# A change to a kernel

A Trainium2 kernel in Tile. Each change is traced through the code before it is run; then its result is given, and at the end why.

## The inputs

From the reference program:

~~~python
D_MODEL = 1024
BATCH = 1
SEQ = 512
DEPTH = 1
CHUNK = 64
QBLK = 128
EPS = 1e-6
REC_HEADS = 4
REC_DK = 128
REC_DV = 128
REC_W = REC_HEADS * REC_DV
ATT_HEADS = 8
ATT_DH = 64
ATT_W = ATT_HEADS * ATT_DH
IDX_HEADS = 8
IDX_DIM = 64
TOPK_MAX = 256
NUM_BUCKETS = 32
MAX_DISTANCE = 128
N_GROUPS = 4
EXPERTS_PER_GROUP = 4
N_EXPERTS = N_GROUPS * EXPERTS_PER_GROUP
TOP_K_EXPERTS = 2
D_EXPERT = 512
MIX_W = REC_W + ATT_W
IN_SIZES = (REC_HEADS * REC_DK,
            REC_HEADS * REC_DK,
            REC_W,
            REC_W,
            ATT_W, ATT_W, ATT_W,
            IDX_HEADS * IDX_DIM,
            IDX_DIM,
            IDX_HEADS)
D_IN = int(sum(IN_SIZES))
IN_OFFSETS = tuple(int(o) for o in np.cumsum(IN_SIZES)[:-1])
kernel_name = 'hymba_hgrn2_dsa_hmoe_block'
_drawn_inputs = setup_inputs
def setup_inputs(seed: int = 0) -> dict:
    key = jax.random.key(seed)
    ks = jax.random.split(key, 24)
    f32 = jnp.float32
    def nrm(k, shape, s):
        return jax.random.normal(k, shape, f32) * s
    D = D_MODEL
    return {
        'x': nrm(ks[0], (BATCH, SEQ, D), 1.0),
        'c': nrm(ks[1], (BATCH, D), 1.0),
        'w_ada': nrm(ks[2], (DEPTH, D, 6 * D), 0.5 * D ** -0.5),
        'b_ada': nrm(ks[3], (DEPTH, 6 * D), 0.02),
        'norm1_g': 1.0 + nrm(ks[4], (DEPTH, D), 0.02),
        'norm2_g': 1.0 + nrm(ks[5], (DEPTH, D), 0.02),
        'w_in': nrm(ks[6], (DEPTH, D, D_IN), D ** -0.5),
        'lb_logits': nrm(ks[7], (DEPTH + 1, REC_HEADS * REC_DK), 0.5),
        'rec_out_g': 1.0 + nrm(ks[8], (DEPTH, REC_W), 0.02),
        'q_norm_g': 1.0 + nrm(ks[9], (DEPTH, ATT_DH), 0.02),
        'k_norm_g': 1.0 + nrm(ks[10], (DEPTH, ATT_DH), 0.02),
        'idx_k_norm_g': 1.0 + nrm(ks[11], (DEPTH, IDX_DIM), 0.02),
        'idx_k_norm_b': nrm(ks[12], (DEPTH, IDX_DIM), 0.02),
        'attn_out_g': 1.0 + nrm(ks[13], (DEPTH, ATT_W), 0.02),
        'rel_bias': nrm(ks[14], (NUM_BUCKETS, ATT_HEADS), 0.5),
        'w_out': nrm(ks[15], (DEPTH, MIX_W, D), MIX_W ** -0.5),
        'w_rg': nrm(ks[16], (DEPTH, D, N_GROUPS), D ** -0.5),
        'b_rg': nrm(ks[17], (DEPTH, N_GROUPS), 0.01),
        'w_re': nrm(ks[18], (DEPTH, D, N_EXPERTS), D ** -0.5),
        'b_re': nrm(ks[19], (DEPTH, N_EXPERTS), 0.01),
        'w1': nrm(ks[20], (DEPTH, N_EXPERTS, D, D_EXPERT), D ** -0.5),
        'w3': nrm(ks[21], (DEPTH, N_EXPERTS, D, D_EXPERT), D ** -0.5),
        'w2': nrm(ks[22], (DEPTH, N_EXPERTS, D_EXPERT, D), D_EXPERT ** -0.5),
    }
def setup_inputs(seed=0):
    import zlib
    import numpy as np
    out = dict(_drawn_inputs(seed))
    spreads = {}
    factors = {'norm1_g': 3.739,
     'norm2_g': 5.973,
     'lb_logits': 6.725,
     'rec_out_g': 8.0,
     'q_norm_g': 8.0,
     'k_norm_g': 8.0,
     'idx_k_norm_g': 5.014,
     'idx_k_norm_b': 5.299,
     'attn_out_g': 8.0,
     'b_rg': 8.0,
     'b_re': 8.0}
    for name, (base, spread) in spreads.items():
        noise = np.random.default_rng([zlib.crc32(name.encode()), seed]).standard_normal(out[name].shape)
        drawn = base * np.exp(spread * noise) if base else spread * noise
        out[name] = __import__('jax').numpy.asarray(drawn.astype(out[name].dtype))
    for name, factor in factors.items():
        out[name] = (out[name] * factor).astype(out[name].dtype)
    return out
~~~

## The kernel

This version passes the check below. Parts that the changes do not touch are left out, as marked.

~~~python
from contextlib import ExitStack
import numpy as np
import concourse.bass as bass
import concourse.tile as tile
from concourse import mybir
from concourse._compat import with_exitstack
F32 = mybir.dt.float32
F32R = mybir.dt.float32r
BF16 = mybir.dt.bfloat16
I32 = mybir.dt.int32
U32 = mybir.dt.uint32
AF = mybir.ActivationFunctionType
OP = mybir.AluOpType
PSUM = bass.MemoryType.PSUM
DRAM = bass.MemoryType.DRAM
T, D, P = 512, 1024, 128
KT = D // P
EPS = 1e-6
BIG = 1e30
MARK = -3e38
LOW = -1e38
AHEAD, WPB, RING, DDB, MWB = 2, 3, 4, 5, 12
TMP = {"nl": 3, "pt": 4, "sq": 2, "zs": 2}
TAIL = "r0 r1 k0 q0 v0 r2 k1 q1 v1 r3 k2 q2 v2 k3 q3 v3"
YACT = True
PUMP = 8
HSTAG = 0
MARGIN = 0
REC_FIRST = False
TOPK_REST = 1400
ADA_WAY = "a", "d"
ADA1 = ["ada0"]
ADA_LEAD = 3
POOL_SPLIT = ()
ADA_BUFS = 1
OUT_ORDER = list(range(8)) if REC_FIRST else [4, 5, 6, 7, 0, 1, 2, 3]
IK_PIECE, IQ0, RF0, RQ0, RI0, RG0, AQ0, AK0, AV0 = 0, 1, 5, 9, 13, 17, 21, 25, 29
CST = {}
_off = 0
for _n, _w in (("ident", 128), ("tri", 128), ("tok", 4), ("slot", 128), ("desc", 16),
               ("bo64", 128), ("hmask", 448), ("sel2", 128)):
    CST[_n] = (_off, _off + _w)
    _off += _w
CST_W, CSM_W = CST["desc"][1], _off - CST["desc"][1]
VEC = {}
_off = 0
for _n, _w in (("c", 8), ("sc1b", 8), ("sh1b", 8), ("n1g", 8), ("lb0", 4), ("lb1", 4), ("recg", 4),
               ("qg", 1), ("kg", 1), ("ikg", 1), ("ikb", 1), ("attg", 4)):
    VEC[_n] = (_off, _off + _w)
    _off += _w
VEC_W = _off
DBG = {}
LOG = []
class Pace:
    RATE = {"pe": 0.417, "act": 0.84, "dve": 1.04, "pool": 2.3}
    def __init__(self):
        self.free = dict.fromkeys(("pe", "act", "dve", "pool", "dma"), 0.0)
        self.at = 0.0
        self.banks = []
    def engine(self, eng, name):
        return Paced(self, eng, name)
    def issue(self, name, n, passes=1):
        t = max(self.free[name], self.at) + 60 + n * passes * self.RATE[name]
        if name == "pe":
            t -= 60
        self.free[name] = t
        self.at = max(self.at, t)
    def move(self, size=1.0):
        t = max(self.free["dma"], self.at) + 1460 * size
        self.free["dma"] = t
        return t + 2000
class Paced:
    def __init__(self, pace, eng, name):
        self.pace, self.eng, self.name = pace, eng, name
    def __getattr__(self, op):
# ... lines 76 to 78 left out
        def call(*a, **k):
            r = f(*a, **k)
            o = k["out"] if "out" in k else a[0]
            n = int(np.prod(o.shape[1:]))
            if op in ("max", "activation"):
                n = int(np.prod(a[1].shape[1:])) + 260 * ("accum_out" in k)
            passes = 1
            if self.name == "pe":
                n = max(n, P)
                passes = 2 if op == "transpose" else (4 if a[1].dtype == F32 else 1) * o.shape[0] / P
            self.pace.issue(self.name, n, passes)
            return r
        return call
@with_exitstack
def hymba_kernel(ctx, tc, x, w_ada, w_in, w_out, w_r, w1, w3, w2, vec, rows, n2g, rb, rel, cst, t5, out):
# ... lines 94 to 99 left out
    def dbg(name, ap):
        if name in DBG:
            sp.dma_start(DBG[name], ap)
    cp = ctx.enter_context(tc.tile_pool(name="cp", bufs=1))
    dp = ctx.enter_context(tc.tile_pool(name="dp", bufs=1, space=DRAM))
    wp = ctx.enter_context(tc.tile_pool(name="wp", bufs=WPB))
    ar = ctx.enter_context(tc.tile_pool(name="ar", bufs=1))
    mp = ctx.enter_context(tc.tile_pool(name="mp", bufs=1))
    mixer = ctx.enter_context(ExitStack())
    ps = mixer.enter_context(tc.tile_pool(name="ps", bufs=2, space=PSUM))
    def place4(tag, shape, dtype, name):
        return ar.tile(shape, dtype, tag=tag, name=name)
    def ring(name="raw"):
        return ar.tile([P, D], F32, tag="raw", name=name, bufs=RING)
    def bank(shape=None, tag="a", bufs=4):
        t = ps.tile(shape or [P, 512], F32, tag=tag, name=tag, bufs=bufs)
        if tag == "a":
            pace.banks.append(None)
            if len(pace.banks) > bufs:
                pace.at = max(pace.at, pace.banks[-1 - bufs] or 0.0)
        return t
    class Side:
        def __init__(self, gen, name):
            self.gen, self.name, self.ready, self.need = gen, name, pace.at, ()
    active, done = [], {}
    def spawn(gen, name=None, first=False):
        s = Side(gen, name)
        active.insert(0, s) if first else active.append(s)
    def eligible(s):
        if all(n in done for n in s.need):
            return max([s.ready] + [done[n] for n in s.need])
        return None
    def resume(s, t):
        keep, pace.at = pace.at, t
        try:
            s.need = next(s.gen) or ()
            s.ready = pace.at
        except StopIteration:
            active.remove(s)
            done[s.name] = pace.at
        for i in range(max(0, len(pace.banks) - 4), len(pace.banks)):
            if pace.banks[i] is None:
                pace.banks[i] = pace.at
        pace.at = keep
    def mark(name):
        done[name] = pace.at
    def pump():
        light = 0
        while light < PUMP:
            now = pace.free["pe"]
            if len(pace.banks) >= 4 and pace.banks[-4] > now:
                return
            for s in active:
                t = eligible(s)
                if t is not None and t + MARGIN <= now:
                    light += s.name[0] == "level"
                    resume(s, t)
                    break
            else:
                return
    def drain(*names):
        while active if not names else not all(n in done for n in names):
            if not any(eligible(s) is not None for s in active):
                raise Exception("stuck " + repr(names) + repr([(s.name, [n for n in s.need if n not in done]) for s in active]))
            t, _, s = min((t, i, s) for i, s in enumerate(active) for t in [eligible(s)] if t is not None)
            resume(s, t)
        if names:
            pace.free["pe"] = max(pace.free["pe"], *(done[n] for n in names))
    act.preload_act_table_set("natural_log_exp_and_others")
    cs = cp.tile([P, CST_W], F32, name="cs")
    vc = cp.tile([P, VEC_W], F32, name="vc")
    act.dma_start(vc, vec)
    act.dma_start(cs[:, 0:P], cst[:, 0:P])
    def C(n):
        a, b = CST[n]
        return cs[:, a:b] if b <= CST_W else csm[:, a - CST_W:b - CST_W]
    def V(n, j=None):
        a, b = VEC[n]
        return vc[:, a:b] if j is None else vc[:, a + j:a + j + 1]
    ident = C("ident")
    eps = cp.tile([P, 1], F32, name="eps")
    dve.memset(eps, EPS)
    ones = cp.tile([P, P], F32, name="ones")
    dve.memset(ones, 1.0)
    modD = dp.tile([8, 512], F32, name="modD")
    lineD = dp.tile([8, 640], F32, name="lineD")
    lineR = dp.tile([8, P, 640], F32, name="lineR")
    tabD = dp.tile([16, P, 12], F32, name="tabD")
    h2D = dp.tile([T, D], F32, name="h2D")
    def tmp(tag, name, shape=None, dtype=F32):
        return mp.tile(shape or [P, T], dtype, tag=tag, name=name, bufs=TMP[tag])
    def rstd_of(dst, src, scale):
        act.activation(dst, src, AF.Ln, bias=eps[0:dst.shape[0]], scale=scale)
        act.activation(dst, dst, AF.Exp, scale=-0.5)
    pair = [None] * KT
    fresh = lambda kt, name, dtype=F32: place4(f"B{kt}", [P, 2, T], dtype, name)
    def set_mix(kt, v):
        if DBG.get("mixT") is not None:
            sp.dma_start(DBG["mixT"][:, kt], v)
        pair[kt] = fresh(kt, "mix", F32R)
        act.copy(pair[kt][:, 0], v)
        dve.tensor_tensor(pair[kt][:, 1], v, pair[kt][:, 0].bitcast(F32), op=OP.subtract)
    cT = cp.tile([P, 8], F32, name="cT")
    act.activation(cT, V("c"), AF.Exp, scale=-1.0)
    dve.tensor_scalar(cT, cT, 1.0, None, op0=OP.add)
    dve.reciprocal(cT, cT)
    dve.tensor_tensor(cT, cT, V("c"), op=OP.mult)
    cB = cp.tile([P, 8, 32], F32, name="cB")
    dve.tensor_copy(cB, cT[:, :, None].to_broadcast([P, 8, 32]))
    def ada_mm(raw, bk, j, k):
        for hf in range(2):
            g = 2 * j + hf
            pe.matmul(bk[32 * g:32 * g + 32], cB[:, k], raw[:, hf * 512:hf * 512 + 512],
                      start=k == 0, stop=k == KT - 1)
    order = [IK_PIECE] + [IQ0 + j for j in range(4)]
    for h in range(4):
        order += [RF0 + h, RQ0 + h, RG0 + h]
    for s in TAIL.split():
        order.append({"k": AK0, "q": AQ0, "v": AV0, "r": RI0}[s[0]] + int(s[1]))
    NZ = len(order)
    stream = [w_in[i] for i in order] + [w_out[i] for i in OUT_ORDER]
    raws, ready = {}, {}
    def fetch(n):
        if n < len(stream) and n not in raws:
            t = ring()
            sp.dma_start(t, stream[n])
            raws[n] = t, pace.move()
    def split(n):
        if n >= len(stream) or n in ready:
            return
        raw, t = raws[n]
        keep, pace.at = pace.at, t
        if n >= NZ:
            c = OUT_ORDER[n - NZ] // 2 % 2
            rv = raw.rearrange("p (k c) -> p k c", k=2)
            pool.tensor_tensor(rv, rv, g1b[:, None, c * 512:c * 512 + 512].to_broadcast([P, 2, 512]), op=OP.mult)
        wh = wp.tile([P, D], F32R, tag="wh", name="wh")
        wl = wp.tile([P, D], F32R, tag="wl", name="wl")
        act.copy(wh, raw)
        dve.tensor_tensor(wl, raw, wh.bitcast(F32), op=OP.subtract)
        ready[n] = wh, wl, pace.at
        fetch(n + RING)
        pace.at = keep
    g1b = mp.tile([P, D], F32, tag="g1b", name="g1b")
    ssq = cp.tile([P, 4], F32, name="ssq")
    gs1 = cp.tile([P, 2, 4], F32, name="gs1")
    sh1 = cp.tile([P, 2, 4], F32, name="sh1")
    hx = []
    with tc.tile_pool(name="hd", bufs=1) as hd:
        xnT = hd.tile([P, KT, T], F32, name="xnT")
        xt, ra = [], []
        for t in range(4):
            xt.append(hd.tile([P, D], F32, name="xt", bufs=4))
# ... lines 253 to 261 left out
        relb = hd.tile([32, 8], F32, name="relb")
        act.dma_start(relb, rel)
        t5s = hd.tile([32, 640], F32, name="t5s")
# ... lines 265 to 269 left out
        for t in range(4):
            xn.append(hd.tile([P, D], F32, name="xn", bufs=4))
# ... lines 272 to 279 left out
        line = hd.tile([8, 640], F32, name="line")
# ... lines 281 to 289 left out
        asb = hd.tile([P, 512], F32, name="asb")
# ... lines 291 to 300 left out
        for k in range(KT):
            hx.append(place4(f"A{k}", [P, 2, T], F32R, "hx"))
            j, b = divmod(k, 4)
            act.activation(hx[k][:, 0], xnT[:, k], AF.Identity, bias=sh1[:, j, b:b + 1], scale=gs1[:, j, b:b + 1])
            (pool if k % 2 else dve).tensor_scalar(xnT[:, k], xnT[:, k], gs1[:, j, b:b + 1], sh1[:, j, b:b + 1],
                                                   op0=OP.mult, op1=OP.add)
            if k:
                dve.tensor_tensor(hx[k - 1][:, 1], xnT[:, k - 1], hx[k - 1][:, 0].bitcast(F32), op=OP.subtract)
        dve.tensor_tensor(hx[7][:, 1], xnT[:, 7], hx[7][:, 0].bitcast(F32), op=OP.subtract)
        dbg("h", xnT)
        for j in range(4):
            pool.dma_start(lineR[2 * j:2 * j + 2], lineD[2 * j:2 * j + 2, None, :].to_broadcast([2, P, 640]))
    pace.banks.clear()
    def mm3(o, ah, al, bh, bl, start, stop):
        pe.matmul(o, ah, bh, start=start, stop=False)
        pe.matmul(o, ah, bl, start=False, stop=False)
        pe.matmul(o, al, bh, start=False, stop=stop)
    def zpiece(n):
        for i in range(AHEAD):
# ... lines 320 to 324 left out
        z = bank(tag="z", bufs=2)
        LOG.append((n, dict(pace.free)))
        for k in range(KT):
            pump()
            kc = slice(k * P, (k + 1) * P)
            pace.at = 0.0
            mm3(z, wh[:, kc], wl[:, kc], hx[k][:, 0], hx[k][:, 1], k == 0, k == KT - 1)
        pace.at = pace.free["pe"]
        return z
    counts = {}
    def turn(kind, n):
        i = counts.get(kind, 0)
        counts[kind] = i + 1
        return (kind, i), [(kind, i - n)] if i >= n else ()
    gp = mixer.enter_context(ExitStack())
    heads = gp.enter_context(tc.tile_pool(name="heads", bufs=1))
    csm = heads.tile([P, CSM_W], F32, name="csm")
    sp.dma_start(csm, cst[:, CST_W:])
    hmask = C("hmask").bitcast(U32)
    idm = ident.bitcast(U32)
    on128 = heads.tile([P, P], F32, name="on128")
    dve.memset(on128, 1.0 / 128)
    on64 = heads.tile([P, P], F32, name="on64")
    dve.memset(on64, 1.0 / 64)
    identb = heads.tile([P, P], BF16, name="identb")
    dve.tensor_copy(identb, ident)
    scanm = heads.tile([P, T], F32, name="scanm")
    dve.memset(scanm, 1.0)
    dve.memset(scanm.rearrange("p (s c) -> p s c", s=4)[:, :, 0:1], 0.0)
    keys = lambda name, shape=None, dtype=F32R: heads.tile(shape or [P, 2, T], dtype, tag="kk", name=name, bufs=2)
    ikT = keys("ikT")
    iwT = heads.tile([P, 4, 8], F32, name="iwT")
    negm = heads.tile([P, 1280], BF16, name="negm")
    NB = [128 * (b + 1) for b in range(4)]
    NOFF = [0, 128, 384, 768]
    dve.memset(negm[:, 0:128], 0.0)
    dve.memset(negm[0:64, 64:128], BIG)
    def ik_gen(z, zn):
        zs = tmp("zs", "zs")
        act.copy(zs, z)
        mark(zn)
        yield
        mu = bank()
        pe.matmul(mu, on64[0:64], zs[0:64], start=True, stop=True)
        pw = bank([P, 4, P])
        for t in range(4):
            pe.transpose(pw[:, t], zs[:, t * P:(t + 1) * P], ident)
        xc = tmp("zs", "xc")
        dve.tensor_tensor(xc[0:64], zs[0:64], mu[0:64], op=OP.subtract)
        act.activation(iwT, pw[:, :, 64:72], AF.Copy, scale=8.0 ** -0.5 / 8)
        sq = tmp("sq", "sq")
        act.activation(sq[0:64], xc[0:64], AF.Square)
        yield
        va = bank()
        pe.matmul(va, on64[0:64], sq[0:64], start=True, stop=True)
        rstd_of(sq[0:64], va[0:64], 1.0)
        dve.tensor_tensor(xc[0:64], xc[0:64], sq[0:64], op=OP.mult)
        dve.tensor_scalar(xc[0:64], xc[0:64], V("ikg")[0:64], V("ikb")[0:64], op0=OP.mult, op1=OP.add)
# ... lines 383 to 386 left out
    score = [None, heads.tile([P, 256], F32, name="score1"), scores[:, 0:384], scores[:, 512:1024]]
# ... lines 388 to 409 left out
    m8 = heads.tile([P, 3, 8], F32, name="m8")
# ... lines 411 to 424 left out
    lbc = cp.tile([P, 2, 4], F32, name="lbc")
    lbm = cp.tile([P, 4], F32, name="lbm")
# ... lines 427 to 434 left out
    qgn = cp.tile([P, 1], F32, name="qgn")
    dve.tensor_scalar(qgn, V("qg"), -0.125, None, op0=OP.mult)
    def work(name, shape=None, bufs=2):
        return heads.tile(shape or [P, T], F32, tag=name, name=name, bufs=bufs)
# ... lines 439 to 442 left out
    def sigmoid(z):
        s = tmp("nl", "sg")
        act.activation(s, z, AF.Sigmoid)
        return s
    def rf_gen(h, z, zn):
        s = sigmoid(z)
        mark(zn)
        fT[h] = work("f", bufs=4)
        dve.tensor_scalar(fT[h], s, lbc[:, 1, h:h + 1], lbc[:, 0, h:h + 1], op0=OP.mult, op1=OP.add)
        yield
    def rq_gen(h, z, zn):
        s = sigmoid(z)
        pair[h] = fresh(h, "qg")
        dve.tensor_tensor(pair[h][:, 0], z, s, op=OP.mult)
        mark(zn)
        yield
    def rg_gen(h, z, zn):
        s = sigmoid(z)
        dve.scalar_tensor_tensor(pair[h][:, 1], z, V("recg", h), s, op0=OP.mult, op1=OP.mult)
        mark(zn)
        yield
    def value_gen(z, zn, put, need2=()):
        me, need = turn("zs", TMP["zs"])
        zs = tmp("zs", "zs")
        act.copy(zs, z)
        mark(zn)
        yield need2
        pv = bank([P, 4, P])
        for t in range(4):
            pe.transpose(pv[:, t], zs[:, t * P:(t + 1) * P], ident)
        put(pv)
        mark(me)
    def ri_gen(h, z, zn):
        def put(pv):
            vR[h] = work("v", [P, 4, P])
            act.copy(vR[h], pv)
        return value_gen(z, zn, put, [("hgrn", h - 2)] if h > 1 else ())
# ... lines 480 to 510 left out
    def hgrn_gen(h):
# ... lines 512 to 553 left out
        S = work("S", [P, 3, P])
# ... lines 555 to 599 left out
    def av_gen(j, z, zn):
        def put(pv):
            vT[j] = work("vv", [P, 4, P])
            act.copy(vT[j], pv)
        return value_gen(z, zn, put)
# ... lines 605 to 612 left out
        nl = tmp("nl", "nl")
# ... lines 614 to 620 left out
        pt = bank([P, 4, P])
# ... lines 622 to 668 left out
        act.activation(sq, sq, AF.Exp, scale=-0.5)
# ... lines 670 to 713 left out
    def mod_rows(dst, r):
        pool.dma_start(dst, bass.AP(tensor=modD.tensor, offset=modD.offset + r * 512, ap=[[0, P], [1, D]]))
# ... lines 716 to 736 left out
    xm = [place4(f"A{t}", [P, D], F32, "xm") for t in range(4)]
    for t in range(4):
        sp.dma_start(xm[t], x[t * P:(t + 1) * P, :])
    gs2b, sh2b, g2b = (place4(f"A{4 + i}", [P, D], F32, n) for i, n in enumerate(("gs2b", "sh2b", "g2b")))
    rbb = mp.tile([P, 20], F32, name="rbb")
    wr = mp.tile([P, KT, 20], F32, name="wr")
    L = mp.tile([P, 4, 20], F32, name="L")
    ss2 = mp.tile([P, 4], F32, name="ss2")
    cb = mp.tile([P, 20], F32, name="cb")
# ... lines 746 to 753 left out
    NP = len(pieces)
    late = [0, 1, 2, 3] if REC_FIRST else [4, 5, 6, 7]
    spots = [lambda: mw.tile([P, D], F32, tag="w", name="w", bufs=MWB)] * MWB
    spots += [ring] * RING
    spots += [lambda i=i: place4(f"B{i}", [P, D], F32, "w") for i in range(8) if i not in late]
    spots += [lambda i=i: place4(f"A{i}", [P, D], F32, "w") for i in (0, 1, 2, 3, 4, 5, 7)]
    spots += [lambda i=i: place4(f"B{i}", [P, D], F32, "w") for i in late]
    spots += [lambda: mp.tile([P, D], F32, tag="g1b", name="w")]
    NS = len(spots)
    held, split_w = {}, {}
    def load(n):
        if n < NP and n not in held:
            src, e, q = pieces[n]
            held[n] = spots[n % NS]()
            sp.dma_start(held[n], src[e][:, q * D:(q + 1) * D])
    def loads(n):
        for i in range(n):
            load(i)
    def rows_gen():
        yield ["ada1", ("o", 3)]
        mod_rows(gs2b, 4)
        mod_rows(sh2b, 2)
        mod_rows(g2b, 6)
        n2b = place4("A7", [P, D], F32, "n2b")
        sp.dma_start(n2b, bass.AP(tensor=n2g.tensor, offset=n2g.offset, ap=[[0, P], [1, D]]))
        pace.at += 6000
        yield
        dve.scalar_tensor_tensor(gs2b, gs2b, 1.0, n2b, op0=OP.add, op1=OP.mult)
        yield
        pc = bank(tag="o", bufs=1)
        for kh in range(2):
            shT, gsT = tmp("zs", "shT"), tmp("zs", "gsT")
            for src, dst in ((sh2b, shT), (gs2b, gsT)):
                pt = bank([P, 4, P])
                for k in range(4):
                    pe.transpose(pt[:, k], src[:, (4 * kh + k) * P:(4 * kh + k + 1) * P], ident)
                act.copy(dst, pt.rearrange("p a b -> p (a b)"))
            yield
            for k in range(4):
                pe.matmul(pc[:, 0:20], shT[:, k * P:(k + 1) * P], wr[:, 4 * kh + k],
                          start=kh + k == 0, stop=4 * kh + k == 7)
            gc = gsT.rearrange("p (a b) -> p a b", a=4)[:, :, 0:1]
            w4 = wr[:, 4 * kh:4 * kh + 4]
            dve.tensor_tensor(w4, w4, gc.to_broadcast([P, 4, 20]), op=OP.mult)
            yield
        dve.tensor_tensor(cb, pc[:, 0:20], rbb, op=OP.add)
    def post_gen(t):
        yield ["rows"]
        h2 = place4(f"B{late[t % 2]}", [P, D], F32, "h2")
        act.activation(h2, xm[t], AF.Square, accum_out=ss2[:, t:t + 1])
        rstd_of(ss2[:, t:t + 1], ss2[:, t:t + 1], 1.0 / D)
        hT = place4(f"B{late[2 + t % 2]}", [P, KT, P], F32, "hT")
        for kh in range(2):
            pt = bank([P, 4, P])
            for k in range(4):
                pe.transpose(pt[:, k], xm[t][:, (kh * 4 + k) * P:(kh * 4 + k + 1) * P], ident)
            (act.copy if kh else dve.tensor_copy)(hT[:, kh * 4:kh * 4 + 4], pt)
        act.dma_start(out[t * P:(t + 1) * P, :], xm[t])
        yield
        pr = bank()
        for k in range(KT):
            pe.matmul(pr[:, 0:20], hT[:, k], wr[:, k], start=k == 0, stop=k == KT - 1)
        dve.scalar_tensor_tensor(L[:, t], pr[:, 0:20], ss2[:, t:t + 1], cb, op0=OP.mult, op1=OP.add)
        dve.scalar_tensor_tensor(h2, xm[t], ss2[:, t:t + 1], gs2b, op0=OP.mult, op1=OP.mult)
        dve.tensor_tensor(h2, h2, sh2b, op=OP.add)
        act.dma_start(h2D[t * P:(t + 1) * P, :], h2)
    spawn(rows_gen(), "rows")
    for half in range(2):
        kts = late if half == 0 else [k for k in range(8) if k not in late]
        if half == 0:
            drain(*[("hgrn", h) if REC_FIRST else ("att", h) for h in range(4)])
        else:
            drain()
            gp.close()
            mw = ctx.enter_context(tc.tile_pool(name="mw", bufs=1, reuse_waits="tile"))
            loads(MWB)
        for c in range(2):
            cc = slice(c * 512, (c + 1) * 512)
            n = NZ + half * 4 + c * 2
            for t in range(4):
                tt = slice(t * P, (t + 1) * P)
                o = bank(tag="z", bufs=2)
                for p in range(2):
                    for i in range(WPB):
                        split(n + i)
                    wh, wl, at = ready[n + p]
                    for k in range(2):
                        pump()
                        mx = pair[kts[p * 2 + k]]
                        kc = slice(k * 512, k * 512 + 512)
                        pace.at = at
                        mm3(o, mx[:, 0, tt], mx[:, 1, tt], wh[:, kc], wl[:, kc], p + k == 0, p + k == 2)
                dve.tensor_tensor(xm[t][:, cc], xm[t][:, cc], o, op=OP.add)
                if half and c:
                    spawn(post_gen(t), ("post", t))
    drain()
    loads(MWB + RING + 4)
    dbg("L", L)
    AX = mybir.AxisListType.X
    G, E = L[:, :, 0:4], L[:, :, 4:20]
    def small(n, name):
        return mw.tile([P, 4, n], F32, name=name)
    def first_max(src, n, name):
        mx = small(1, name + "m")
        oh = small(n, name + "o")
        dve.reduce_max(mx, src, axis=AX)
        dve.tensor_tensor(oh, src, mx.to_broadcast([P, 4, n]), op=OP.is_equal)
        dve.tensor_tensor(oh, oh, C("desc")[:, None, 16 - n:16].to_broadcast([P, 4, n]), op=OP.mult)
        m2 = small(1, name + "n")
        dve.reduce_max(m2, oh, axis=AX)
        dve.tensor_tensor(oh, oh, m2.to_broadcast([P, 4, n]), op=OP.is_equal)
        return mx, oh
    gmax, goh = first_max(G, 4, "g")
    ge = small(4, "ge")
    gate = small(1, "gate")
    dve.tensor_tensor(ge, G, gmax.to_broadcast([P, 4, 4]), op=OP.subtract)
    act.activation(ge, ge, AF.Exp)
    dve.tensor_scalar(goh, goh, BIG, -BIG, op0=OP.mult, op1=OP.add)
    em = small(16, "em")
    dve.tensor_tensor(em.rearrange("p t (g e) -> p t g e", g=4), E.rearrange("p t (g e) -> p t g e", g=4),
                      goh[:, :, :, None].to_broadcast([P, 4, 4, 4]), op=OP.add)
    t1, o1 = first_max(em, 16, "a")
    dve.scalar_tensor_tensor(em, o1, -3 * BIG, em, op0=OP.mult, op1=OP.add)
    t2v, o2 = first_max(em, 16, "b")
    w2v = small(1, "w2v")
    w1v = small(1, "w1v")
    dve.tensor_tensor(w2v, t2v, t1, op=OP.subtract)
    act.activation(w2v, w2v, AF.Exp)
    sel = small(16, "sel")
    dve.tensor_tensor(sel, o1, o2, op=OP.add)
    pM = bank([P, 4, 16])
    pN = bank([P, 16])
    for t in range(4):
        for s in range(t):
            pe.matmul(pM[:, t], ones, sel[:, s], start=s == 0, stop=False)
        pe.matmul(pM[:, t], C("tri"), sel[:, t], start=t == 0, stop=True)
    for t in range(4):
        pe.matmul(pN, ones, sel[:, t], start=t == 0, stop=t == 3)
    comb = small(16, "comb")
    dve.reduce_sum(gate, ge, axis=AX)
    dve.reciprocal(gate, gate)
    dve.tensor_scalar(w1v, w2v, 1.0, None, op0=OP.add)
    dve.reciprocal(w1v, w1v)
    dve.tensor_tensor(w1v, w1v, gate, op=OP.mult)
    dve.tensor_tensor(w2v, w2v, w1v, op=OP.mult)
    dve.tensor_tensor(o1, o1, w1v.to_broadcast([P, 4, 16]), op=OP.mult)
    dve.tensor_tensor(o2, o2, w2v.to_broadcast([P, 4, 16]), op=OP.mult)
    dve.tensor_tensor(comb, o1, o2, op=OP.add)
    dbg("comb", comb)
    cnt = mw.tile([P, 16], F32, name="cnt")
    tokb = C("tok")[:, :, None].to_broadcast([P, 4, 16])
    pair2 = mw.tile([P, 4, 16, 2], F32, name="pair")
    dve.tensor_copy(pair2[:, :, :, 0], tokb)
    dve.tensor_copy(pair2[:, :, :, 1], comb)
    dve.tensor_copy(cnt, pN)
    pA, pos = small(16, "pA"), small(16, "pos")
    dve.tensor_tensor(pA, cnt[:, None, :].to_broadcast([P, 4, 16]), tokb, op=OP.add)
    dve.tensor_tensor(pA, pA, pM, op=OP.subtract)
    dve.tensor_tensor(pos, pM, pA, op=OP.subtract)
    dve.tensor_tensor(pos, pos, sel, op=OP.mult)
    dve.tensor_tensor(pos, pos, pA, op=OP.add)
    cmx = mw.tile([P, 1], I32, name="cmx")
    dve.reduce_max(cmx, cnt, axis=AX)
    idx = mw.tile([P, 16], I32, name="idx")
    wts = mw.tile([P, 16], F32, name="wts")
    mixer.close()
    loads(NS)
    pq = ctx.enter_context(tc.tile_pool(name="pq", bufs=1, space=PSUM))
    def split2(n):
        if n >= NP or n in split_w:
            return
        raw = held[n]
        wh = wp.tile([P, D], F32R, tag="wh", name="wh")
        wl = wp.tile([P, D], F32R, tag="wl", name="wl")
        act.copy(wh, raw)
        (pool if n % 12 in POOL_SPLIT else dve).tensor_tensor(wl, raw, wh.bitcast(F32), op=OP.subtract)
        split_w[n] = wh, wl
        load(n + NS)
    count = [0]
    def piece():
        n = count[0]
        count[0] += 1
        for i in range(WPB):
            split2(n + i)
        return split_w.pop(n)
    pI = pq.tile([P, 16, 2], F32, tag="i", name="pI")
    OH, XE, XT, HS, HT = {}, {}, {}, {}, {}
    def match(e):
        OH[e] = tmp("pt", "oh", [P, 4, P])
        dve.tensor_tensor(OH[e], C("slot")[:, None, :].to_broadcast([P, 4, P]),
                           pos[:, :, e:e + 1].to_broadcast([P, 4, P]), op=OP.is_equal)
    def place(e):
        oh = OH.pop(e)
        for t in range(4):
            pe.matmul(pI[:, e], oh[:, t], pair2[:, t, e], start=t == 0, stop=t == 3)
        dve.tensor_copy(idx[:, e:e + 1], pI[:, e, 0:1])
        dve.tensor_copy(wts[:, e:e + 1], pI[:, e, 1:2])
    def gather(e):
        XE[e] = mw.tile([P, D], F32, tag="xe", name="xe", bufs=1)
        pool.indirect_dma_start(out=XE[e], out_offset=None, in_=h2D,
                                in_offset=bass.IndirectOffsetOnAxis(ap=idx[:, e:e + 1], axis=0))
    def turn(e):
        xe = XE.pop(e)
        xh = mw.tile([P, KT, P], F32R, tag="xh", name="xh", bufs=1)
        xl = mw.tile([P, KT, P], F32R, tag="xl", name="xl", bufs=1)
        for kh in range(2):
            pt = pq.tile([P, 4, P], F32, tag="t", name="pt", bufs=2)
            ks = slice(kh * 4, kh * 4 + 4)
            for k in range(4):
                pe.transpose(pt[:, k], xe[:, (kh * 4 + k) * P:(kh * 4 + k + 1) * P], ident)
            act.copy(xh[:, ks], pt)
            dve.tensor_tensor(xl[:, ks], pt, xh[:, ks].bitcast(F32), op=OP.subtract)
        XT[e] = xh, xl
    def up(e, w):
        xh, xl = XT[e]
        o = pq.tile([P, 512], F32, tag=f"h{w}", name="h")
        for n in range(4):
            wh, wl = piece()
            for i in range(2):
                k = 2 * n + i
                c = slice(512 * i, 512 * i + 512)
                mm3(o, xh[:, k], xl[:, k], wh[:, c], wl[:, c], k == 0, k == KT - 1)
        return o
    def act_mul(e, h1, h3):
        s = tmp("nl", "s")
        act.activation(s, h1, AF.Silu)
        dve.tensor_tensor(s, s, h3, op=OP.mult)
        HS[e] = s
    def turn_h(e):
        s = HS.pop(e)
        a = tmp("sq", "hh", [P, 4, P], F32R)
        b = tmp("zs", "hl", [P, 4, P], F32R)
        pt = pq.tile([P, 4, P], F32, tag="t", name="pt", bufs=2)
        for k in range(4):
            pe.transpose(pt[:, k], s[:, k * P:(k + 1) * P], ident)
        act.copy(a, pt)
        dve.tensor_tensor(b, pt, a.bitcast(F32), op=OP.subtract)
        HT[e] = a, b
    def down(e, mid=None):
        a, b = HT.pop(e)
        o = [pq.tile([P, 512], F32, tag=f"y{c}", name="y") for c in range(2)]
        for k in range(4):
            wh, wl = piece()
            for c in range(2):
                cc = slice(512 * c, 512 * c + 512)
                mm3(o[c], a[:, k], b[:, k], wh[:, cc], wl[:, cc], k == 0, k == 3)
            if k == 1 and mid:
                mid()
        y = mw.tile([P, D], F32, tag="yo", name="yo", bufs=1)
        for c in range(2):
            cc = slice(512 * c, 512 * c + 512)
            if YACT:
                act.activation(y[:, cc], o[c], AF.Copy, scale=wts[:, e:e + 1])
            else:
                dve.scalar_tensor_tensor(y[:, cc], o[c], wts[:, e:e + 1], g2b[:, cc], op0=OP.mult, op1=OP.mult)
        if YACT:
            pool.tensor_tensor(y, y, g2b, op=OP.mult)
        pool.indirect_dma_start(out=out, out_offset=bass.IndirectOffsetOnAxis(ap=idx[:, e:e + 1], axis=0),
                                in_=y, in_offset=None, compute_op=OP.add)
    def further():
        tab = mw.tile([P, 16, 4, 3], F32, tag="w", name="tab", bufs=MWB)
        tv = tab.rearrange("p e t c -> p t e c")
        dve.tensor_copy(tv[:, :, :, 0], pos)
        dve.tensor_copy(tv[:, :, :, 1:3], pair2)
        sp.dma_start(tabD.rearrange("e p c -> p e c"), tab.rearrange("p e t c -> p e (t c)"))
        for c in range(1, 4):
            with tc.For_i(0, 16) as e:
                one = bass.ds(e, 1)
                te = mw.tile([P, 4, 3], F32, name="te")
                sp.dma_start(te.rearrange("p t c -> p (t c)"), tabD[one].rearrange("e p c -> (e p) c"))
                oh = mw.tile([P, 4, P], F32, tag="oh", name="oh", bufs=2)
                for t in range(4):
                    dve.tensor_scalar(oh[:, t], C("slot"), float(P * c), te[:, t, 0:1], op0=OP.add, op1=OP.is_equal)
                pI = pq.tile([P, 512], F32, tag="y0", name="pI")
                for t in range(4):
                    pe.matmul(pI[:, 0:2], oh[:, t], te[:, t, 1:3], start=t == 0, stop=t == 3)
                ix = mw.tile([P, 1], I32, name="ix")
                wt = mw.tile([P, 1], F32, name="wt")
                dve.tensor_copy(ix, pI[:, 0:1])
                dve.tensor_copy(wt, pI[:, 1:2])
                xe = mw.tile([P, D], F32, tag="xe", name="xe", bufs=1)
                pool.indirect_dma_start(out=xe, out_offset=None, in_=h2D,
                                        in_offset=bass.IndirectOffsetOnAxis(ap=ix, axis=0))
                xT = mw.tile([P, KT, P], F32, tag="w", name="xTf", bufs=MWB)
                for kh in range(2):
                    pt = pq.tile([P, 4, P], F32, tag="t", name="pt", bufs=2)
                    for k in range(4):
                        pe.transpose(pt[:, k], xe[:, (kh * 4 + k) * P:(kh * 4 + k + 1) * P], ident)
                    act.copy(xT[:, kh * 4:kh * 4 + 4], pt)
                hs = []
                for src in (w1, w3):
                    o = pq.tile([P, 512], F32, tag=f"h{src is w3:d}", name="h")
                    for n in range(4):
                        raw = mw.tile([P, D], F32, tag="w", name="raw", bufs=MWB)
                        sp.dma_start(raw, src[one].rearrange("e p c -> (e p) c")[:, n * D:(n + 1) * D])
                        for i in range(2):
                            k = 2 * n + i
                            pe.matmul(o, xT[:, k], raw[:, 512 * i:512 * i + 512], start=k == 0, stop=k == KT - 1)
                    hs.append(o)
                s = mw.tile([P, 512], F32, tag="s", name="s", bufs=1)
                act.activation(s, hs[0], AF.Silu)
                dve.tensor_tensor(s, s, hs[1], op=OP.mult)
                hT = mw.tile([P, 4, P], F32, tag="w", name="hTf", bufs=MWB)
                pt = pq.tile([P, 4, P], F32, tag="t", name="pt", bufs=2)
                for k in range(4):
                    pe.transpose(pt[:, k], s[:, k * P:(k + 1) * P], ident)
                act.copy(hT, pt)
                o = [pq.tile([P, 512], F32, tag=f"y{i}", name="y") for i in range(2)]
                for k in range(4):
                    raw = mw.tile([P, D], F32, tag="w", name="raw", bufs=MWB)
                    sp.dma_start(raw, w2[one].rearrange("e p c -> (e p) c")[:, k * D:(k + 1) * D])
                    for i in range(2):
                        pe.matmul(o[i], hT[:, k], raw[:, 512 * i:512 * i + 512], start=k == 0, stop=k == 3)
                y = mw.tile([P, D], F32, tag="yo", name="yo", bufs=1)
                for i in range(2):
                    cc = slice(512 * i, 512 * i + 512)
                    dve.scalar_tensor_tensor(y[:, cc], o[i], wt, g2b[:, cc], op0=OP.mult, op1=OP.mult)
                pool.indirect_dma_start(out=out, out_offset=bass.IndirectOffsetOnAxis(ap=ix, axis=0),
                                        in_=y, in_offset=None, compute_op=OP.add)
    match(0)
    match(1)
    place(0)
    gather(0)
    place(1)
    turn(0)
    gather(1)
    for e in range(16):
        if e + 2 < 16:
            match(e + 2)
        h1 = up(e, 0)
        h3 = up(e, 1)
# ... lines 1085 to 1091 left out
        if e:
            down(e - 1, lambda: turn_h(e))
        else:
            turn_h(e)
    down(15)
    most = nc.values_load(cmx[0:1, 0:1], min_val=0, max_val=T)
    with tc.If(most > P):
        further()
def _constants():
    c = np.zeros((P, CST_W + CSM_W), np.float32)
    def put(n, a):
        o = CST[n][0]
        c[:a.shape[0], o:o + a.shape[1]] = a
    s = np.arange(P)[:, None]
    put("ident", np.eye(P))
    put("bo64", (s // 64 == s.T // 64) / 64.0)
    hm = np.zeros((P, 7, 64))
# ... lines 1109 to 1112 left out
    put("hmask", hm.reshape(P, 448))
    put("tri", s < s.T)
    put("sel2", np.arange(2)[:, None] == s.T // 64)
    put("tok", s + P * np.arange(4)[None])
    put("desc", np.broadcast_to(16.0 - np.arange(16)[None], (P, 16)))
    put("slot", np.broadcast_to(np.arange(P)[None], (P, P)))
    nb, max_exact, far = 16, 8, 128
# ... lines 1120 to 1132 left out
    def piece(cols):
        return cols.reshape(KT, P, P).transpose(1, 0, 2).reshape(P, KT * P)
# ... lines 1135 to 1143 left out
    def put(n, b):
        v[:, VEC[n][0]:VEC[n][1]] = b.reshape(VEC[n][1] - VEC[n][0], P).T
# ... lines 1146 to 1163 left out
_INS = ["x", "w_ada", "w_in", "w_out", "w_r", "w1", "w3", "w2", "vec", "rows", "n2g", "rb", "rel", "cst", "t5"]
def kernel(**inputs):
    import concourse.bacc as bacc
    from concourse.bass_utils import run_bass_kernel_spmd
    arrays = _layout({n: np.asarray(a) for n, a in inputs.items()})
    nc = bacc.Bacc("TRN2", target_bir_lowering=False, num_devices=1)
    args = [nc.dram_tensor(f"in_{n}_dram", arrays[n].shape, mybir.dt.from_np(arrays[n].dtype),
                           kind="ExternalInput").ap() for n in _INS]
    out = nc.dram_tensor("out_0_dram", (T, D), F32, kind="ExternalOutput").ap()
    with tile.TileContext(nc) as tc:
        hymba_kernel(tc, *args, out)
    r = run_bass_kernel_spmd(nc, [{f"in_{n}_dram": arrays[n] for n in _INS}], core_ids=[0])
    return r.results[0]["out_0_dram"].reshape(1, T, D)
~~~

## The check

Each version is built for the chip and then run in the instruction-level simulator with its race detector on. The run must end, and the outputs must be finite and agree with the reference within bounds. A version can fail by a data race, a semaphore race, a deadlock, NaN or inf, wrong values, a read of memory that it has not written, or a refusal by the build. The simulator fills memory that was never written with NaN and refuses most reads of bytes that still belong to an earlier tile. Tile gives a tile its slot at its first write; tiles of one tag take their slots in the order in which the code first writes them, while other ready work may be reordered; a deadlock over slots is found when the kernel is built.

## Change 1, to the kernel above

~~~diff
--- before.py
+++ after.py
@@ -31,6 +31,7 @@
 ADA_WAY = "a", "d"
 ADA1 = ["ada0"]
 ADA_LEAD = 3
+POST_D = True
 POOL_SPLIT = ()
 ADA_BUFS = 1
 OUT_ORDER = list(range(8)) if REC_FIRST else [4, 5, 6, 7, 0, 1, 2, 3]
@@ -797,26 +798,36 @@
             dve.tensor_tensor(w4, w4, gc.to_broadcast([P, 4, 20]), op=OP.mult)
             yield
         dve.tensor_tensor(cb, pc[:, 0:20], rbb, op=OP.add)
+    hsq = mp.tile([P, 4, 2], F32, name="hsq")
+    h2s, prs = [None] * 4, []
     def post_gen(t):
         yield ["rows"]
-        h2 = place4(f"B{late[t % 2]}", [P, D], F32, "h2")
-        act.activation(h2, xm[t], AF.Square, accum_out=ss2[:, t:t + 1])
-        rstd_of(ss2[:, t:t + 1], ss2[:, t:t + 1], 1.0 / D)
+        if not prs:
+            prs.append(bank([P, 4, 20], tag="u", bufs=1))
+        h2 = h2s[t] = place4(f"B{late[t % 2]}", [P, D], F32, "h2")
         hT = place4(f"B{late[2 + t % 2]}", [P, KT, P], F32, "hT")
         for kh in range(2):
+            cc = slice(512 * kh, 512 * kh + 512)
             pt = bank([P, 4, P])
             for k in range(4):
                 pe.transpose(pt[:, k], xm[t][:, (kh * 4 + k) * P:(kh * 4 + k + 1) * P], ident)
-            (act.copy if kh else dve.tensor_copy)(hT[:, kh * 4:kh * 4 + 4], pt)
-        act.dma_start(out[t * P:(t + 1) * P, :], xm[t])
-        yield
-        pr = bank()
-        for k in range(KT):
-            pe.matmul(pr[:, 0:20], hT[:, k], wr[:, k], start=k == 0, stop=k == KT - 1)
-        dve.scalar_tensor_tensor(L[:, t], pr[:, 0:20], ss2[:, t:t + 1], cb, op0=OP.mult, op1=OP.add)
-        dve.scalar_tensor_tensor(h2, xm[t], ss2[:, t:t + 1], gs2b, op0=OP.mult, op1=OP.mult)
-        dve.tensor_tensor(h2, h2, sh2b, op=OP.add)
+            (dve.tensor_copy if POST_D else act.copy)(hT[:, kh * 4:kh * 4 + 4], pt)
+            pool.tensor_tensor(h2[:, cc], xm[t][:, cc], gs2b[:, cc], op=OP.mult)
+            act.activation(tmp("nl", "sc"), xm[t][:, cc], AF.Square, accum_out=hsq[:, t, kh:kh + 1])
+            if kh:
+                act.activation(ss2[:, t:t + 1], hsq[:, t, 1:2], AF.Ln, bias=hsq[:, t, 0:1], scale=1.0 / D)
+                act.activation(ss2[:, t:t + 1], ss2[:, t:t + 1], AF.Exp, scale=-0.5)
+                act.dma_start(out[t * P:(t + 1) * P, :], xm[t])
+            else:
+                dve.tensor_scalar(hsq[:, t, 0:1], hsq[:, t, 0:1], 1.0 / D, EPS, op0=OP.mult, op1=OP.add)
+            yield
+            for k in range(4 * kh, 4 * kh + 4):
+                pe.matmul(prs[0][:, t], hT[:, k], wr[:, k], start=k == 0, stop=k == KT - 1)
+            if not kh:
+                yield [("xm", t)]
+        dve.scalar_tensor_tensor(h2, h2, ss2[:, t:t + 1], sh2b, op0=OP.mult, op1=OP.add)
         act.dma_start(h2D[t * P:(t + 1) * P, :], h2)
+        dve.scalar_tensor_tensor(L[:, t], prs[0][:, t], ss2[:, t:t + 1], cb, op0=OP.mult, op1=OP.add)
     spawn(rows_gen(), "rows")
     for half in range(2):
         kts = late if half == 0 else [k for k in range(8) if k not in late]
@@ -827,12 +838,22 @@
             gp.close()
             mw = ctx.enter_context(tc.tile_pool(name="mw", bufs=1, reuse_waits="tile"))
             loads(MWB)
+            onesb, trib, slotb = (mw.tile([P, P], BF16, name=n) for n in ("onesb", "trib", "slotb"))
+            pair2 = mw.tile([P, 4, 16, 5], BF16, name="pair")
+            pool.memset(onesb, 1.0)
+            pool.tensor_copy(trib, C("tri"))
+            pool.tensor_copy(slotb, C("slot"))
+            pool.tensor_copy(pair2[:, :, :, 0], C("tok")[:, 0:1, None].to_broadcast([P, 4, 16]))
+            pool.tensor_tensor(pair2[:, :, :, 1], C("tok")[:, :, None].to_broadcast([P, 4, 16]),
+                               C("tok")[:, 0:1, None].to_broadcast([P, 4, 16]), op=OP.subtract)
         for c in range(2):
             cc = slice(c * 512, (c + 1) * 512)
             n = NZ + half * 4 + c * 2
             for t in range(4):
                 tt = slice(t * P, (t + 1) * P)
                 o = bank(tag="z", bufs=2)
+                if half and c:
+                    spawn(post_gen(t), ("post", t))
                 for p in range(2):
                     for i in range(WPB):
                         split(n + i)
@@ -845,10 +866,15 @@
                         mm3(o, mx[:, 0, tt], mx[:, 1, tt], wh[:, kc], wl[:, kc], p + k == 0, p + k == 2)
                 dve.tensor_tensor(xm[t][:, cc], xm[t][:, cc], o, op=OP.add)
                 if half and c:
-                    spawn(post_gen(t), ("post", t))
+                    mark(("xm", t))
     drain()
     loads(MWB + RING + 4)
     dbg("L", L)
+    OH = {}
+    def match(e):
+        OH[e] = tmp("pt", "oh", [P, 4, P], BF16)
+        dve.tensor_tensor(OH[e], slotb[:, None, :].to_broadcast([P, 4, P]),
+                           posb[:, :, e:e + 1].to_broadcast([P, 4, P]), op=OP.is_equal)
     AX = mybir.AxisListType.X
     G, E = L[:, :, 0:4], L[:, :, 4:20]
     def small(n, name):
@@ -879,16 +905,26 @@
     w1v = small(1, "w1v")
     dve.tensor_tensor(w2v, t2v, t1, op=OP.subtract)
     act.activation(w2v, w2v, AF.Exp)
-    sel = small(16, "sel")
-    dve.tensor_tensor(sel, o1, o2, op=OP.add)
-    pM = bank([P, 4, 16])
-    pN = bank([P, 16])
-    for t in range(4):
-        for s in range(t):
-            pe.matmul(pM[:, t], ones, sel[:, s], start=s == 0, stop=False)
-        pe.matmul(pM[:, t], C("tri"), sel[:, t], start=t == 0, stop=True)
-    for t in range(4):
-        pe.matmul(pN, ones, sel[:, t], start=t == 0, stop=t == 3)
+    sel = mw.tile([P, 5, 16], BF16, name="sel")
+    dve.memset(sel[:, 4], 0.0)
+    dve.tensor_tensor(sel[:, 0:4], o1, o2, op=OP.add)
+    pM = bank([P, 5, 16])
+    pe.matmul(pM, trib, sel, start=True, stop=False)
+    for s in range(1, 5):
+        pe.matmul(pM[:, s:5], onesb, sel[:, 0:5 - s], start=False, stop=s == 4)
+    pA, pos = small(16, "pA"), small(16, "pos")
+    tokb = C("tok")[:, :, None].to_broadcast([P, 4, 16])
+    posb = mw.tile([P, 4, 16], BF16, name="posb")
+    first, cnt = pM[:, 0:4], pM[:, 4]
+    dve.tensor_tensor(pA, cnt[:, None, :].to_broadcast([P, 4, 16]), tokb, op=OP.add)
+    dve.tensor_tensor(pA, pA, first, op=OP.subtract)
+    dve.tensor_tensor(pos, first, pA, op=OP.subtract)
+    dve.tensor_tensor(pos, pos, sel[:, 0:4], op=OP.mult)
+    dve.tensor_tensor(pos, pos, pA, op=OP.add)
+    dve.tensor_copy(posb, pos)
+    match(0)
+    cmx = mw.tile([P, 1], I32, name="cmx")
+    dve.reduce_max(cmx, cnt, axis=AX)
     comb = small(16, "comb")
     dve.reduce_sum(gate, ge, axis=AX)
     dve.reciprocal(gate, gate)
@@ -900,20 +936,11 @@
     dve.tensor_tensor(o2, o2, w2v.to_broadcast([P, 4, 16]), op=OP.mult)
     dve.tensor_tensor(comb, o1, o2, op=OP.add)
     dbg("comb", comb)
-    cnt = mw.tile([P, 16], F32, name="cnt")
-    tokb = C("tok")[:, :, None].to_broadcast([P, 4, 16])
-    pair2 = mw.tile([P, 4, 16, 2], F32, name="pair")
-    dve.tensor_copy(pair2[:, :, :, 0], tokb)
-    dve.tensor_copy(pair2[:, :, :, 1], comb)
-    dve.tensor_copy(cnt, pN)
-    pA, pos = small(16, "pA"), small(16, "pos")
-    dve.tensor_tensor(pA, cnt[:, None, :].to_broadcast([P, 4, 16]), tokb, op=OP.add)
-    dve.tensor_tensor(pA, pA, pM, op=OP.subtract)
-    dve.tensor_tensor(pos, pM, pA, op=OP.subtract)
-    dve.tensor_tensor(pos, pos, sel, op=OP.mult)
-    dve.tensor_tensor(pos, pos, pA, op=OP.add)
-    cmx = mw.tile([P, 1], I32, name="cmx")
-    dve.reduce_max(cmx, cnt, axis=AX)
+    rest = small(16, "rest")
+    dve.tensor_copy(pair2[:, :, :, 2], comb)
+    dve.tensor_tensor(rest, comb, pair2[:, :, :, 2], op=OP.subtract)
+    dve.tensor_copy(pair2[:, :, :, 3], rest)
+    dve.tensor_tensor(pair2[:, :, :, 4], rest, pair2[:, :, :, 3], op=OP.subtract)
     idx = mw.tile([P, 16], I32, name="idx")
     wts = mw.tile([P, 16], F32, name="wts")
     mixer.close()
@@ -936,18 +963,14 @@
         for i in range(WPB):
             split2(n + i)
         return split_w.pop(n)
-    pI = pq.tile([P, 16, 2], F32, tag="i", name="pI")
-    OH, XE, XT, HS, HT = {}, {}, {}, {}, {}
-    def match(e):
-        OH[e] = tmp("pt", "oh", [P, 4, P])
-        dve.tensor_tensor(OH[e], C("slot")[:, None, :].to_broadcast([P, 4, P]),
-                           pos[:, :, e:e + 1].to_broadcast([P, 4, P]), op=OP.is_equal)
+    pI = pq.tile([P, 16, 5], F32, tag="i", name="pI")
+    XE, XT, HS, HT = {}, {}, {}, {}
     def place(e):
         oh = OH.pop(e)
         for t in range(4):
             pe.matmul(pI[:, e], oh[:, t], pair2[:, t, e], start=t == 0, stop=t == 3)
-        dve.tensor_copy(idx[:, e:e + 1], pI[:, e, 0:1])
-        dve.tensor_copy(wts[:, e:e + 1], pI[:, e, 1:2])
+        dve.reduce_sum(idx[:, e:e + 1], pI[:, e, 0:2], axis=AX)
+        dve.reduce_sum(wts[:, e:e + 1], pI[:, e, 2:5], axis=AX)
     def gather(e):
         XE[e] = mw.tile([P, D], F32, tag="xe", name="xe", bufs=1)
         pool.indirect_dma_start(out=XE[e], out_offset=None, in_=h2D,
@@ -1014,7 +1037,8 @@
         tab = mw.tile([P, 16, 4, 3], F32, tag="w", name="tab", bufs=MWB)
         tv = tab.rearrange("p e t c -> p t e c")
         dve.tensor_copy(tv[:, :, :, 0], pos)
-        dve.tensor_copy(tv[:, :, :, 1:3], pair2)
+        dve.tensor_copy(tv[:, :, :, 1], C("tok")[:, :, None].to_broadcast([P, 4, 16]))
+        dve.tensor_copy(tv[:, :, :, 2], comb)
         sp.dma_start(tabD.rearrange("e p c -> p e c"), tab.rearrange("p e t c -> p e (t c)"))
         for c in range(1, 4):
             with tc.For_i(0, 16) as e:
@@ -1070,10 +1094,9 @@
                     dve.scalar_tensor_tensor(y[:, cc], o[i], wt, g2b[:, cc], op0=OP.mult, op1=OP.mult)
                 pool.indirect_dma_start(out=out, out_offset=bass.IndirectOffsetOnAxis(ap=ix, axis=0),
                                         in_=y, in_offset=None, compute_op=OP.add)
-    match(0)
-    match(1)
     place(0)
     gather(0)
+    match(1)
     place(1)
     turn(0)
     gather(1)
~~~

### Trace

1. The hunks in order.
 - `POST_D = True`: a constant.
 - `post_gen`: rewritten around `hsq` (32 bytes a partition), `h2s`, one PSUM tile `prs[0]` `[P,4,20]` (tag "u", bufs=1), the "nl" temporaries and `h2`/`hT` under the same B tags.
 - half 1: five early `mw` writes (`onesb`, `trib`, `slotb`, `pair2` columns 0 and 1); spawning moves before the matmuls of t, and `mark(("xm", t))` follows the add.
 - `match`: moved up, bf16. The counts use one bank `pM` `[P,5,16]`.
 - `pair2`: five bf16 columns. `place`: two `reduce_sum`. `further` reads `comb`. `match(1)` moves.

2. PSUM space. The printed tags are "a" 4, "z" 2 and "o" 1, which is 7 banks; "u" with one makes 8. Other "u" uses would lie in left-out generators and share that slot. 4*20*4 = 320 bytes fit one bank.

3. Counts. `pe.matmul(pM, trib, sel, start=True, ...)` writes all 80 columns, so every bit is set. For s=1, `pM[:, 1:5]` gains sel[0..3]; for s=4, `pM[:, 4:5]` gains sel[0]. Row 4 starts from `dve.memset(sel[:, 4], 0.0)` and collects sel[3], sel[2], sel[1], sel[0]: the total. Row 3 collects sel[2], sel[1], sel[0]: the prefix. All are 0/1 operands with fp32 sums. Each DVE instruction has one PSUM input (`cnt` or `first`), which the Trainium skill permits.

4. bf16 exactness. Could `posb` match a false slot? Integers to 256 are exact in bf16 and larger ones round to at least 256, so none falls into 0..127. Token = p (at most 127) plus 128*t, both exact. The weight is split into three bf16 parts whose sum recovers fp32 closely. Columns 0..4 of `pair2` are all written before `place(0)`.

5. `pI` `[P,16,5]`: each expert's four matmuls run together before the next expert's `start`, so clearing bits harms no open group. `reduce_sum` into int32 `idx` adds two exact integers; the destination is 4 bytes wide. That builder check cannot be settled from the page, but a 4-byte output is not plainly low precision.

6. Early `mw` writes: `C("tri")`, `C("slot")` and `C("tok")` end within `CST_W`, so they come from `cs`, not from `csm`, which `gp.close()` frees. Pool reads SBUF only.

7. Statistics. `hsq[:, t, 0]` becomes ss0/D + EPS; Ln takes ss1 times 1/D with that bias, giving mean square plus EPS. The sum is right. The half kh=0 reads columns 0:512 of `xm[t]`, finished in the c=0 pass; kh=1 waits for `("xm", t)`.

8. The router accumulation. `pe.matmul(prs[0][:, t], hT[:, k], wr[:, k], start=k == 0, stop=k == KT - 1)` now runs in two parts, k=0..3 and k=4..7, with yields between. All four t share one bank over all 128 partitions. The Trainium skill's PSUM page says that `first_mm` clears the written-bits of the whole 2 KiB bank in the quadrants written, and that a later matmul without it overwrites where the bit is clear. So: can part one of t+1 be issued between part one and part two of t?

9. Name the stages of `post_gen(t)`: A (transposes kh=0), B (matmuls 0..3), C (transposes kh=1, after xm t), D (matmuls 4..7). The fault needs B(t+1) before D(t). `Pace` decides the order. Take PE time 0 at c=1, t=0, with DVE about 590 ahead. An mm3 costs 640, a group of transposes 427, a DVE half-row 592, pool 1237, the accumulating Square 708, B or D 854.

10. First trips. The split of the last `w_out` piece takes DVE to about 1715. A(0) runs at 640 and is ready near 4313. The add marks xm 0 near 4905, where post 1 is also ready. In t=1 the pump at 4917 runs B(0), then C(0) at once, since post 0 stands first in `active`, then A(1). D(0) is ready near 8860, B(1) near 10030. In t=2 D(0) goes first, then B(1), C(1), A(2). No clobber here: in `pump` list order favours the older side.

11. The last trip. D(1) is ready near 14490, B(2) near 15670, A(3) near 16260. PE at the last pump of t=3 stands near 14310, so nothing is resumed and the loop ends. `drain()` then takes over, with `t, _, s = min(...)`, the smallest time rather than list order. D(1) goes, with PE until about 15800. B(2) goes next, PE until about 16660, so C(2) is eligible at 16660.

12. A(3) at 16260 is smaller, so A(3) is resumed before C(2). Its DVE, pool and ACT work ends near 20650, which becomes the ready time of B(3). C(2) then queues behind it on the same engines and D(2) is ready near 23300. The smallest is B(3): `start=True` at k=0 on `prs[0][:, 3]` clears the bits of `prs[0][:, 2]`, still open. D(2) then starts at k=4 with `start=False`, finds its bits clear and overwrites. The sum of k=0..3 for tile 2 is lost.

13. How firm is this? The absolute times depend on left-out lines, as `__getattr__` and the earlier pacing are cut. The pattern does not depend on one number: once two sides sit in `drain()` with A(3) ready before C(2), both A and C queue on shared engines and B(3) precedes D(2). No line orders B(t+1) after D(t); `yield [("xm", t)]` orders only against the output add. The old code held all eight matmuls of one group together in its own `bank()`.

14. Slots. `h2` of t+2 reuses B{late[t%2]} of t. In the trips above A(2) comes after D(0) and A(3) after D(1), so the tile is free before its next first write. The same holds for `hT`.

15. Weighing. Arithmetic, formats and space close. The open accumulation groups in bank "u" do not: on the chip, losing half of the contraction for 128 tokens gives finite but wrong router logits, hence other experts. On the chip nothing is raised. The forecast is wrong values, with a remaining chance that the real pacing keeps the groups apart.

Verdict before the run: it gives wrong values (chance of passing: 30 in 100).

### Result

The version was refused by the build.

~~~text
ValueError: Not accumulating in float32! This might be a precision bug. Fix or silence `with nc.allow_low_precision(reason=...):`
  line 1197, in kernel: hymba_kernel(tc, *args, out)
  line 1097, in hymba_kernel: place(0)
  line 972, in place: dve.reduce_sum(idx[:, e:e + 1], pI[:, e, 0:2], axis=AX)
  line 81, in call: r = f(*a, **k)
~~~

## Trying a fix

The message comes from `dve.reduce_sum(idx[:, e:e + 1], pI[:, e, 0:2], axis=AX)` in `place(0)`: an additive reduction whose output is not float32. `idx` is declared `[P, 16], I32`. The change split the token into two columns, p and 128*t, and let the sum land straight in `idx`; the old line was a plain `tensor_copy` with conversion. Step 5 noticed the type but left the check open. The repair tried here adds in float32 and converts afterwards. A `tensor_tensor` add of the two columns would take two tensor inputs from PSUM, so the reduction stays. `wts[:, e:e + 1]` is float32 and is overwritten by the weight sum anyway, so it can hold the token first, with no new tile. The neighbouring sum into `wts` is already float32, and `reduce_max` into `cmx` adds nothing.

~~~diff
--- before.py
+++ after.py
@@ -970,5 +970,6 @@
         for t in range(4):
             pe.matmul(pI[:, e], oh[:, t], pair2[:, t, e], start=t == 0, stop=t == 3)
-        dve.reduce_sum(idx[:, e:e + 1], pI[:, e, 0:2], axis=AX)
+        dve.reduce_sum(wts[:, e:e + 1], pI[:, e, 0:2], axis=AX)
+        dve.tensor_copy(idx[:, e:e + 1], wts[:, e:e + 1])
         dve.reduce_sum(wts[:, e:e + 1], pI[:, e, 2:5], axis=AX)
     def gather(e):
~~~

The sum is now float32 and exact up to 511, and the copy converts a whole number to int32. Tile orders the copy before the weight sum overwrites `wts`, and no space is added. The remaining risk is the one of steps 8 to 13: `prs[0]` holds groups of several tiles in one bank, and a `start=True` between two halves would lose a half sum. Its order rests on close pacing times, so the odds are about even. Chance of passing: 54 in 100.

The patched version was refused by the build.

~~~text
ValueError: Not enough space for pool "mw" with 74.09375 kb per partition, max_allocated=0 in MemoryType.SB. There was 73.09375 kb per partition left
  Pool allocated at kernel.py:839
  line 1198, in kernel: hymba_kernel(tc, *args, out)
~~~

### A second try, on top of the first

The first fault is gone: `place` builds, and space, which it hid, now shows. Pool "mw" wants 74.09375 kb against 73.09375 kb left, so 1024 bytes are missing. In `mw` the change adds `onesb`, `trib`, `slotb` 768, `posb` 128, `rest` 256 and `pair2` 128, and saves 96 on `sel` and 64 on `cnt`: 1120 net. `hsq` takes 32 from the remainder. The room can come from a tile that needs none of its own. In `further`, `s` owns 2048 bytes under tag "s"; it fits a slot of tag "w", as the equally large `hT` does. The patch also closes what steps 8 to 12 found: part one of t + 1 may clear part two's bits of t in `prs[0]`, so it must wait for a mark set after tile t's last matmul.

~~~diff
--- before.py
+++ after.py
@@ -821,9 +821,10 @@
             else:
                 dve.tensor_scalar(hsq[:, t, 0:1], hsq[:, t, 0:1], 1.0 / D, EPS, op0=OP.mult, op1=OP.add)
-            yield
+            yield [("router", t - 1)] if t and not kh else ()
             for k in range(4 * kh, 4 * kh + 4):
                 pe.matmul(prs[0][:, t], hT[:, k], wr[:, k], start=k == 0, stop=k == KT - 1)
             if not kh:
                 yield [("xm", t)]
+        mark(("router", t))
         dve.scalar_tensor_tensor(h2, h2, ss2[:, t:t + 1], sh2b, op0=OP.mult, op1=OP.add)
         act.dma_start(h2D[t * P:(t + 1) * P, :], h2)
@@ -1076,5 +1077,5 @@
                             pe.matmul(o, xT[:, k], raw[:, 512 * i:512 * i + 512], start=k == 0, stop=k == KT - 1)
                     hs.append(o)
-                s = mw.tile([P, 512], F32, tag="s", name="s", bufs=1)
+                s = mw.tile([P, 512], F32, tag="w", name="s", bufs=MWB)
                 act.activation(s, hs[0], AF.Silu)
                 dve.tensor_tensor(s, s, hs[1], op=OP.mult)
~~~

Dropping tag "s" frees 2048 bytes and 1024 were missing, so `mw` fits. The loop already rotates larger and equal tiles through "w", and few are live when `s` is written. The new need makes no cycle: the last part of tile t waits only for its own `xm`. Matmul groups then follow one another in `prs[0]`. What remains is slot order of `h2` and `hT` between t and t + 2, left-out uses of "u", and rounding in the new statistics. Chance of passing: 77 in 100.

The patched version passed the check.

The run confirms that the float32 detour builds, that `mw` fits and that the values agree; it was not run on a chip. The patch cures both refusals. The router wait was not tested alone: it gives up overlap of one tile's part one with the previous tile's part two, and no run shows it was needed. In "may clear part two's bits of t" the bits meant are those that part one of t set and that part two needs. The result does not say whether the `If` branch with `further` was taken, so the agreement of the values may not cover the moved `s`. "must wait" is too strong; separate banks would also do.

## Why change 1 failed

The rule comes from the message: the builder refuses a sum reduction whose result is not float32, even where the sum is an exact integer, unless the code allows it with `nc.allow_low_precision(reason=...)`. Before the change `idx` was written by a `tensor_copy`, a conversion without a sum, so the check never applied. `dve.reduce_max(cmx, cnt, axis=AX)` into int32 came before the refused line without complaint.

The first refusal hid a second one, whose rule is a total: all the tags of a pool, each counted with its buffers, have to fit in what the pools still open leave of a partition. Small named tiles count in full there, even those that live briefly. By the printed sizes the kernel before the change had 128 bytes to spare, if no left-out line shifts the count.

On a chip. The build refuses this version, so no program exists and nothing reaches a chip.

The trace in hindsight. Step 5 went wrong. It had the right line and left it with "cannot be settled from the page, but a 4-byte output is not plainly low precision". It took element width for the test, while the message asks for float32. The printed code showed an `I32` output on a new sum where only a copy had stood.

Step 2 added up PSUM banks, but no step added up what the new tiles take in `mw`. The amount left could not be read from the page; the growth could. Step 15 then said "Arithmetic, formats and space close", although step 5 had left the format open and SBUF had not been counted.

Steps 8 to 13 describe a separate fault: groups of different t interleaved in the one bank `prs[0]`. The clearing rule rests on the PSUM page, but the schedule is an estimate. No run tested it, since the patched version already holds part one of t + 1 behind part two of t. Even if it holds, it acts only in a program that builds, so the verdict of wrong values named the wrong kind of failure.

To carry over. When a change makes a `reduce_sum` write a tile that is not float32, expect the builder's accumulation check to refuse it unless it is explicitly allowed, even if the sum is an exact integer. Add up the bytes a change adds to each SBUF pool as well as its PSUM banks. A build refusal ranks ahead of any fault in values.
